# A change to a kernel

A Trainium2 kernel in raw Bass. Each change is traced through the code before it is run; then its result is given, and at the end why.

## The inputs

From the reference program:

~~~python
D_MODEL = 1024
BATCH = 1
SEQ = 512
DEPTH = 2
DEC_BATCH = 8
DEC_SEQ = 16
PAST_LEN = 1024
CHUNK = 64
A_HEADS = 16
A_HEAD_DIM = 64
A_WIDTH = A_HEADS * A_HEAD_DIM
A_DECAY_RANK = 64
A_ICLR_RANK = 64
A_GATE_RANK = 128
A_COLS = 3 * A_WIDTH + A_DECAY_RANK + A_ICLR_RANK + A_GATE_RANK
A_GN_EPS = 64e-5
B_HEADS = 4
B_KEY_DIM = 256
B_VAL_DIM = 512
B_QK_WIDTH = B_HEADS * B_KEY_DIM
B_V_WIDTH = B_HEADS * B_VAL_DIM
B_COLS = 2 * B_QK_WIDTH + 2 * B_V_WIDTH
GATE_COLS = 2 * D_MODEL
IN_COLS = A_COLS + B_COLS + GATE_COLS
FFN_HIDDEN = 4 * D_MODEL
ROPE_BASE = 10000.0
NORM_EPS = 1e-6
kernel_name = 'hybrid_rwkv7_retention_streaming_encoder_step'
_drawn_inputs = setup_inputs
def setup_inputs(seed: int = 0) -> dict:
    key = jax.random.key(seed)
    ks = jax.random.split(key, 32)
    f32 = jnp.float32
    def nrm(i, shape, scale):
        return jax.random.normal(ks[i], shape, f32) * scale
    return {
        'x_prompt': nrm(0, (BATCH, SEQ, D_MODEL), 1.0),
        'x_sample': nrm(1, (DEC_BATCH, DEC_SEQ, D_MODEL), 1.0),
        'state_shift': nrm(2, (DEPTH, DEC_BATCH, A_COLS), 1.0),
        'state_rwkv': nrm(3, (DEPTH, DEC_BATCH, A_HEADS, A_HEAD_DIM, A_HEAD_DIM), 0.3),
        'state_ret': nrm(4, (DEPTH, DEC_BATCH, B_HEADS, B_KEY_DIM, B_VAL_DIM), 0.3),
        'c_prompt': nrm(5, (BATCH, D_MODEL), 1.0),
        'c_sample': nrm(6, (DEC_BATCH, D_MODEL), 1.0),
        'ada_w': nrm(7, (DEPTH, D_MODEL, 6 * D_MODEL), 0.5 * D_MODEL ** -0.5),
        'ada_b': nrm(8, (DEPTH, 6 * D_MODEL), 0.02),
        'norm_pre': 1.0 + nrm(9, (DEPTH, 2, D_MODEL), 0.02),
        'norm_post': 1.0 + nrm(10, (DEPTH, 2, D_MODEL), 0.02),
        'w_in': nrm(11, (DEPTH, D_MODEL, IN_COLS), D_MODEL ** -0.5),
        'a_mu': jax.random.uniform(ks[12], (DEPTH, A_COLS), f32, 0.0, 1.0),
        'a_w0': jax.random.uniform(ks[13], (DEPTH, A_WIDTH), f32, -6.0, -1.0),
        'a_w2': nrm(14, (DEPTH, A_DECAY_RANK, A_WIDTH), 0.1),
        'a_a0': nrm(15, (DEPTH, A_WIDTH), 0.1),
        'a_a2': nrm(16, (DEPTH, A_ICLR_RANK, A_WIDTH), 0.5 * A_ICLR_RANK ** -0.5),
        'a_g2': nrm(17, (DEPTH, A_GATE_RANK, A_WIDTH), A_GATE_RANK ** -0.5),
        'a_kk': 0.85 + nrm(18, (DEPTH, A_WIDTH), 0.05),
        'a_ka': 1.0 + nrm(19, (DEPTH, A_WIDTH), 0.05),
        'a_rk': nrm(20, (DEPTH, A_HEADS, A_HEAD_DIM), 0.1),
        'a_ln_w': 1.0 + nrm(21, (DEPTH, A_WIDTH), 0.02),
        'a_ln_b': nrm(22, (DEPTH, A_WIDTH), 0.02),
        'w_branch_a': nrm(23, (DEPTH, A_WIDTH, D_MODEL), A_WIDTH ** -0.5),
        'w_branch_b': nrm(24, (DEPTH, B_V_WIDTH, D_MODEL), B_V_WIDTH ** -0.5),
        'w_out': nrm(25, (DEPTH, D_MODEL, D_MODEL), D_MODEL ** -0.5),
        'w_ffn_up': nrm(26, (DEPTH, D_MODEL, FFN_HIDDEN), D_MODEL ** -0.5),
        'w_ffn_down': nrm(27, (DEPTH, FFN_HIDDEN, D_MODEL), FFN_HIDDEN ** -0.5),
    }
def setup_inputs(seed=0):
    import zlib
    import numpy as np
    out = dict(_drawn_inputs(seed))
    spreads = {}
    factors = {'norm_post': 4.794, 'a_ln_w': 8.0, 'a_ln_b': 8.0}
    for name, (base, spread) in spreads.items():
        noise = np.random.default_rng([zlib.crc32(name.encode()), seed]).standard_normal(out[name].shape)
        drawn = base * np.exp(spread * noise) if base else spread * noise
        out[name] = __import__('jax').numpy.asarray(drawn.astype(out[name].dtype))
    for name, factor in factors.items():
        out[name] = (out[name] * factor).astype(out[name].dtype)
    return out
~~~

## The kernel

This version passes the check below. Parts that the changes do not touch are left out, as marked.

~~~python
import numpy as np
import concourse.bass as bass
from concourse import mybir
from contextlib import ExitStack
F32 = mybir.dt.float32
F32R = mybir.dt.float32r
ACT = mybir.ActivationFunctionType
ALU = mybir.AluOpType
D = 1024
DEPTH = 2
SEQ, DEC_B, DEC_T, PAST = 512, 8, 16, 1024
TOK = SEQ + DEC_B * DEC_T
HALF = TOK // 2
NBLK = TOK // 128
PB = SEQ // 128
KD = D // 128
A_COLS, B_COLS = 3328, 6144
A_T = A_COLS // 128
PAIRS = 8
RH, RK, RV = 4, 256, 512
# ... lines 21 to 24 left out
NSTREAM = 1 + DEC_B
SCR = 20508
# ... lines 27 to 42 left out
def shape_constants():
# ... lines 44 to 72 left out
    scale = float(RK) ** -0.5
# ... lines 74 to 91 left out
def filler(l, p):
    out = []
    start = number_jobs()[0]
    for i in range(Z_TILES[p]):
        t = sum(Z_TILES[:p]) + i
        out.append((start[l, f"z{p}"] + i, t, t % 12 >= 8))
# ... lines 98 to 103 stand in the diff
    return l * SPILLED + SPILLED - 8 + 2 * h + i
def jobs_of_layer():
    jobs = [("lora", 2, 8, "a"), ("rkv0", 3, 8, "a")]
    for p in range(PAIRS):
        jobs.append((f"z{p}", Z_TILES[p], 8, "a"))
        if p < PAIRS - 1:
            jobs.append((f"rkv{p + 1}", 3, 8, "a"))
        if p % 4 == 3:
            jobs.append((f"ba{p // 4}", 8, 4, "v"))
    jobs.append(("gate0", 8, 8, "a"))
    for h in range(RH):
        jobs.append((f"g{h}", 2, 8, "a"))
        jobs.append((f"bb{h}", 8, 4, "v"))
    jobs.append(("out", 8, 8, "v"))
    for f in range(8):
        jobs.append((f"up{f}", 4, 8, "a"))
        jobs.append((f"down{f}", 8, 4, "v"))
    return jobs
# ... lines 122 to 131 left out
RET_PE = ["tr"] + [f"s{b}" for b in range(NBLK)] + ["sp"] + [f"ss{b}" for b in range(DEC_B)] + ["rn"]
RET_VE = ["rope", "ks"] + [f"p{b}" for b in range(NBLK)] + ["qx"] + [f"ss{b}" for b in range(DEC_B)] + ["var", "y0", "y1", "split0", "split"]
RET_AC = [f"v{b}" for b in range(NBLK)] + ["k", "sp"] + [f"ysq{v}" for v in range(4)] + ["sd", "hi0", "hi1"]
def rw_pe():
    out = ["wi", "ss", "bs"] + [f"t{b}" for b in range(NBLK)] + [f"s{j}" for j in range(2 * NBLK)] + ["z"]
    out += [f"lt{g}" for g in range(3)]
    for lv in range(1, LEVELS):
        out += [f"T{lv}.{g}" for g in rw_groups(lv)]
        out += x_marks(lv)
    out += ["uw", "sT"]
    for c in range(PB):
        out += [f"u{c}"] * (c > 0) + [f"new{c}"]
    return out + ["spo", "su", "y", "snew", "sout", "gn1", "gate", "gn2"]
# ... lines 145 to 159 left out
    return [f"{w}{lv}.{g}" for g in rw_groups(lv) for w in ("X", "XT")[last_level(lv, g):]]
def four(name):
    return [f"{name}.{j}" for j in range(4)]
def pre_marks(tag):
    out = []
    for j in range(5):
        out += [f"hx{tag}.{j}"] * (j < 4) + [f"h{tag}.{j - 1}"] * (j > 0)
    return out
def count_marks(head, rw, ba, ret, tail):
    out = []
    for l in range(DEPTH):
        out += [(l, n) for n in head(l)]
        for p in range(PAIRS):
            out += [(l, "rw", p, n) for n in rw]
        for h in range(RH):
            out += [(l, "rt", h, n) for n in ret]
        out += [(l, n) for n in tail(l)]
# ... lines 177 to 189 stand in the diff
    START, FREED_BY, KT = number_jobs()
    TILES = len(FREED_BY)
# ... lines 192 to 194 left out
    with ExitStack() as ctx:
        def sb(name, cols, dt=F32):
            return ctx.enter_context(nc.sbuf_tensor(name, [128, cols], dt))
        def sem(name):
            return ctx.enter_context(nc.semaphore(name))
        h_hi, h_lo = sb("h_hi", KD * TOK, F32R), sb("h_lo", KD * TOK, F32R)
        r_hi, r_lo = sb("r_hi", 4 * TOK, F32R), sb("r_lo", 4 * TOK, F32R)
        w_raw, w_hi, w_lo = sb("w_raw", 2 * D), sb("w_hi", 2 * D, F32R), sb("w_lo", 2 * D, F32R)
# ... lines 203 to 209 stand in the diff
        acc = sb("acc", KD * TOK)
        scr = sb("scr", SCR)
        ps = ctx.enter_context(nc.psum_tensor("ps", [128, 8, 512], F32))
# ... lines 213 to 215 left out
        R = (tiles(r_hi), tiles(r_lo))
        WR, WH, WL = (b[:].rearrange("p (s k n) -> p s k n", s=2, n=128) for b in (w_raw, w_hi, w_lo))
# ... lines 218 to 224 stand in the diff
        P_W0, P_A0, P_KK, P_KA, P_RK, P_LW, P_LB = (106 + 8 * i for i in range(7))
        def cut(at, cols, n=None):
            v = scr[:, at:at + cols]
# ... lines 228 to 234 stand in the diff
        RS, at3 = cut(at3, TOK)
# ... lines 236 to 242 stand in the diff
        ic, at = cut(at, TOK)
        kk, at = cut(at, TOK)
        bo, at = cut(at, TOK)
        cu, at = cut(at, TOK)
        lam, at = cut(at, TOK)
        t1, at = cut(at, TOK)
        gt = lam
        RM, _ = cut(at - 2 * TOK, 1024, 128)
        x_at = at
        ATR, at = cut(at, NBLK * 512, 512)
        XM, _ = cut(x_at, 2 * NBLK * 128, 128)
        XTM, _ = cut(x_at + 2 * NBLK * 128, 2 * NBLK * 128, 128)
        BKM, _ = cut(x_at, 2048, 128)
        lt_at = at
        LTI, at = cut(at, 2 * NBLK * 128, 128)
        TNS, _ = cut(lt_at, 1024, 128)
        WM, _ = cut(lt_at, 1024, 128)
        ak_at = at
        AKT, at = cut(at, 2 * NBLK * 128, 128)
        STS, _ = cut(ak_at, 1024, 128)
        BRT, at = cut(at, 2 * NBLK * 128, 128)
        KRT, at = cut(at, 2 * NBLK * 128, 128)
        TOKB, at = cut(at, NBLK * 512, 128)
        S, at = cut(at, 128)
        SS, at = cut(at, 128)
        TN, at = cut(at, 128)
        PC, at = cut(at, PB + DEC_B)
        MID, at = cut(at, PB)
        EM, at = cut(at, PB)
        SN, at = cut(at, 1024, 128)
        SPO, at = cut(at, 128)
        assert at <= SCR - 2 * TOK, at
        ZT, _ = cut(SCR - 2 * TOK, 2 * TOK, TOK)
# ... lines 276 to 278 left out
        QKV, at = cut(0, 8 * TOK, TOK)
        Y4 = QKV[:, 4:8]
        YSQ, _ = cut(12 * TOK, 4 * TOK, TOK)
        VG, _ = cut(4 * TOK, 8 * TOK, TOK)
        QX = scr[:, 0:2048].rearrange("p (k b n) -> p k b n", k=2, n=128)
        SG, at = cut(at, 4 * TOK, TOK)
        VT, at = cut(at, NBLK * 512, 512)
        KP, at = cut(at, NBLK * 256, 256)
        PT, at = cut(at, 1280 + 128)
        QD, at = cut(at, 256, 128)
        SR, at = cut(at, 3 * 1024, 1024)
        SPS, at = cut(at, 2 * RV, RV)
        C2, at = cut(at, 2 * TOK + 652 + DEC_T)
        assert at <= SCR - 2 * TOK, at
        RT1, _ = cut(12 * TOK, 2 * TOK, TOK)
# ... lines 294 to 297 left out
        NSR, _ = cut(2 * KD * TOK + 3200, A_COLS)
        SHR, _ = cut(KD * TOK, A_COLS)
        MS, _ = cut(2 * KD * TOK, KD * TOK, TOK)
        G1, _ = cut(KD * TOK, KD * TOK, TOK)
        pe_mark, ve_mark, ac_mark = sem("pe_mark"), sem("ve_mark"), sem("ac_mark")
        ve_order, ac_order = sem("ve_order"), sem("ac_order")
        w_in = [sem("w_in0"), sem("w_in1")]
# ... lines 305 to 317 stand in the diff
        zero_done = sem("zero_done")
        def halves(a):
            return a.rearrange("p (h n) -> p h n", h=2)
        def two_banks(b):
            return ps[:, b:b + 2, 0:HALF]
        w_in_v = io["w_in"].rearrange("l (k p) (c n) -> l c p k n", p=128, n=128)
        up_v = io["w_ffn_up"].rearrange("l (k p) (c n) -> l c p k n", p=128, n=128)
        down_v = io["w_ffn_down"].rearrange("l (f k p) (c n) -> l f c p k n", p=128, k=4, n=128)
# ... lines 326 to 332 stand in the diff
            if name.startswith("rkv"):
                return w_in_v[l, int(name[3:]) + 8 * i]
# ... lines 335 to 340 left out
            if name.startswith("z"):
                h, i = divmod(sum(Z_TILES[:int(name[1:])]) + i, 12)
                base = 26 + 2 * h + i if i < 2 else 34 + 2 * h + i - 2 if i < 4 else 42 + 4 * h + i - 4 if i < 8 else 58 + 4 * h + i - 8
# ... lines 344 to 371 left out
        def wait_mark(eng, which, *key):
            s_, v_ = {"pe": (pe_mark, PEV), "ve": (ve_mark, VEV), "ac": (ac_mark, ACV)}[which]
            eng.wait_ge(s_, v_[key])
        @block.sync
        def _(sp):
            def load_tile(l, name):
                kt = dict((j[0], j[2]) for j in jobs_of_layer())[name]
                def tile(g, i, s):
                    if isinstance(g, int) and g - 4 in spilled:
                        f, place = spilled[g - 4]
                        sp.wait_ge(psum_read_a, freed(g - 3, "a"))
                        sp.dma_start(scratch["z"][place], ZT[:, f % 2]).then_inc(z_out[f % 2], 16)
                    if not isinstance(g, int) or g >= 2:
                        sp.wait_ge(lo_done, g - 1)
                    sp.dma_start(WR[:, s, 0:kt], weight_of(l, name, i)).then_inc(w_in[s], 16)
                job_tiles(sp, l, name, tile, 4 if name[0] == "b" else 2)
            spilled = {}
            for l in range(DEPTH):
                for p in range(PAIRS):
                    for i, (g, place, _) in enumerate(filler(l, p)):
                        spilled[g] = (spill_number(l, p, i), place)
                for h in range(RH):
                    for i in range(2):
                        spilled[START[l, f"g{h}"] + i] = (gate_number(l, h, i), SPILLED - 8 + 2 * h + i)
# ... lines 396 to 423 stand in the diff
                    src = io[nm][l]
                    src = src.rearrange("a b -> (a b)") if len(src.shape) == 2 else src
                    n = src.shape[0] // 128
                    po.dma_start(PR[r0:r0 + n, col:col + 128], src.rearrange("(t n) -> t n", n=128)).then_inc(par_in, 16)
                po.dma_start(lw[0:64, 0:D], io["a_w2"][l]).then_inc(lw_in, 16)
                po.dma_start(lw[64:128, 0:D], io["a_a2"][l]).then_inc(lw_in, 16)
                po.dma_start(lw[:, D:2 * D], io["a_g2"][l]).then_inc(lw_in, 16)
# ... lines 431 to 436 stand in the diff
                po.dma_start(scratch["x"], X).then_inc(x_out, 16)
# ... lines 438 to 441 left out
                for p in range(PAIRS):
# ... lines 443 to 450 left out
                    for q in range(2):
                        sl = slice(64 * q, 64 * q + 64)
                        po.dma_start(SN[sl, :, sl], io["state_rwkv"][l, :, 2 * p + q].rearrange("b v k -> v b k")).then_inc(rw_in, 16)
# ... lines 454 to 460 left out
                po.dma_start(C2[:, 0:2 * TOK], io["const2"][:, 0:2 * TOK]).then_inc(ret_in, 16)
                def queries_and_keys(h):
# ... lines 463 to 466 left out
                    for a, src, n in HEAD_CONSTS:
                        po.dma_start(C2[:, 2 * TOK + a:2 * TOK + a + n], io["const2"][:, src + n * h:src + n * (h + 1)]).then_inc(ret_in, 16)
                queries_and_keys(0)
                for h in range(RH):
# ... lines 471 to 476 left out
                    for b in range(DEC_B):
# ... lines 478 to 480 left out
                        po.dma_start(SR[:, n % 3].rearrange("p (k v) -> p k v", k=2),
                                     io["state_ret"][l, b, h].rearrange("(k p) v -> p k v", p=128)).then_inc(sr_in[n % 3], 16)
                    wait_mark(po, "ac", l, "rt", h, "sp")
# ... lines 484 to 495 left out
                for t in range(KD):
                    po.wait_ge(psum_read_v, freed(START[l, f"bb{RH - 1}"] + t, "v"))
                    po.dma_start(MS[:, t], scratch["m"][:, t]).then_inc(m_in, 16)
                    po.dma_start(G1[:, t], scratch["z"][SPILLED - 8 + t]).then_inc(m_in, 16)
                wait_mark(po, "ve", l, "mg3")
                po.dma_start(X, scratch["x"]).then_inc(x_back, 16)
                wait_mark(po, "ac", l, "nsh")
                po.dma_start(outs[2][l], NSR[0:1, :]).then_inc(sh_out, 16)
                po.dma_start(outs[5][l], NSR[1:NSTREAM, :]).then_inc(sh_out, 16)
            for b in range(NBLK):
                wait_mark(po, "ac", DEPTH - 1, f"o{b}")
# ... lines 507 to 509 left out
            po.wait_ge(sh_out, 32 * DEPTH)
        @block.tensor
        def _(pe):
            mark_n = [0]
            def mark(ins, *key):
                mark_n[0] += 1
                assert PEV[key] == mark_n[0], (key, mark_n)
                ins.then_inc(pe_mark, 1)
            def mm(out, lhsT, rhs, start=True, stop=True):
                return pe.matmul(out, lhsT, rhs, start=start, stop=stop, skip_group_check=True)
            def tr(out, in_):
                n = in_.shape[0]
                return pe.transpose(out, in_, c1[0:n, C_ID:C_ID + n])
# ... lines 523 to 568 left out
            def rwkv(l, p):
# ... lines 570 to 572 left out
                def quarter(i, q):
# ... lines 574 to 577 left out
                    for k in (2 * q, 2 * q + 1):
                        for n_, (w, x) in enumerate(((WH, H[0]), (WH, H[1]), (WL, H[0]))):
# ... lines 580 to 585 stand in the diff
                if p % 4 == 0:
                    psum_clear(START[l, f"z{p}"])
# ... lines 588 to 590 left out
                for hf in range(2):
                    mm(ps[:, 2 + hf, 0:HALF], lw[0:64, ch], ZL[0:64, 0, HALF * hf:HALF * hf + HALF])
# ... lines 593 to 665 left out
                pe.wait_ge(rw_in, 32 * (8 * l + p + 1))
# ... lines 667 to 776 left out
            def norm_sums(l, name, wait, src):
                for j in range(4):
                    wait_mark(pe, "ac", l, f"{wait}.{j}")
                    for i in (2 * j, 2 * j + 1):
                        for hf in range(2):
                            last = mm(ps[:, hf, 0:HALF], ones, src[:, i, HALF * hf:HALF * hf + HALF], i == 0, i == KD - 1)
# ... lines 783 to 799 stand in the diff
                    for b in range(NBLK):
                        if b == 4:
                            wait_mark(pe, "ac", l, "x0")
                        for k in range(KD):
# ... lines 804 to 832 stand in the diff
                wait_mark(pe, "ac", l, "lora")
                pe.wait_ge(lw_in, 48 * (l + 1))
# ... lines 835 to 851 left out
                wait_mark(pe, "ve", l, "varm")
# ... lines 853 to 858 left out
            wait_mark(pe, "ve", DEPTH - 1, "x2")
            for b in range(NBLK):
                if b == 4:
                    wait_mark(pe, "ac", DEPTH - 1, "o0")
# ... lines 863 to 866 left out
        def _(ac):
            mark_n, order_n = [0], [0]
            def do(out, in_, f=ACT.Copy, **kw):
                order_n[0] += 1
                ac.activation(out, in_, f, **kw).then_inc(ac_order, 1)
                ac.wait_ge(ac_order, order_n[0])
            def mark(*key):
                mark_n[0] += 1
                assert ACV[key] == mark_n[0], (key, mark_n)
                ac.sem_inc(ac_mark, 1)
            def split(g, s, kt):
# ... lines 878 to 880 left out
                ac.activation(WH[:, s, 0:kt], WR[:, s, 0:kt], ACT.Copy).then_inc(hi_done, 1)
            def gemm(l, name):
                g0, n, kt = START[l, name], *next((j[1], j[2]) for j in jobs_of_layer() if j[0] == name)
                t0 = 40 * l + (8 + 4 * int(name[2:]) if name[:2] == "up" else 0)
                def tile(g, i, s):
                    par_ = i % 2 if isinstance(i, int) else (s - g0) % 2
                    if FREED_BY[g0] == "a":
                        ac.wait_ge(mm_done, g + 1)
                        src = two_banks(2 * s)
                        if name == "lora":
                            ac.activation(halves(ZL[:, i]), src, ACT.Copy).then_inc(psum_read_a, 1)
                        elif name.startswith("rkv"):
                            ac.activation(halves(RKVZ[:, i]), src, ACT.Copy).then_inc(psum_read_a, 1)
                        elif name == "gate0":
                            if not isinstance(i, int) or i >= 2:
                                ac.wait_ge(tmp_used, i + (t0 - 1))
                            ac.activation(halves(ZT[:, par_]), src, ACT.Sigmoid).then_inc(psum_read_a, 1)
                        else:
                            ac.wait_ge(tmp_used, i + (t0 - 1))
# ... lines 900 to 931 left out
            def norm(l, src, sq, tag, ready=None):
                for j in range(4):
                    two = slice(2 * j, 2 * j + 2)
# ... lines 935 to 940 left out
                mark(l, "sd" + tag)
            def high_part(l, tag, g):
                if g:
                    ac.wait_ge(mm_done, g)
                w = int(tag)
# ... lines 946 to 952 stand in the diff
                W = lambda e, n: wait_mark(ac, e, l, "rw", p, n)
                M = lambda n: mark(l, "rw", p, n)
                col = lambda c: par[:, c + p:c + p + 1]
                tiles_ = filler(l, p)
                def beside(i, q):
                    if q == 3:
                        g, _, gate = tiles_[i]
                        f = spill_number(l, p, i)
# ... lines 961 to 967 stand in the diff
                do(halves(lam), two_banks(2), ACT.Sigmoid, bias=col(P_W0))
                do(halves(ic), two_banks(4), ACT.Sigmoid, bias=col(P_A0))
# ... lines 970 to 972 left out
                do(halves(t1), two_banks(6), ACT.Sqrt)
# ... lines 974 to 1045 left out
                if p == 0 and l:
                    ac.wait_ge(mm_done, START[l, "lora"])
# ... lines 1048 to 1050 left out
            def retention(l, h):
# ... lines 1052 to 1092 left out
                for j in range(2):
                    W("ve", f"y{j}")
# ... lines 1095 to 1129 stand in the diff
                wait_mark(ac, "ve", l, "h0.3")
                gemm(l, "lora")
                wait_mark(ac, "ve", l, "lora")
                do(ZL[0:64, 0], ZL[0:64, 0], ACT.Tanh)
                do(ZL[:, 1], ZL[:, 1], ACT.Sigmoid)
                mark(l, "lora")
# ... lines 1136 to 1157 left out
                norm(l, X, S1, "1", lambda j: wait_mark(ac, "ve", l, f"xm.{j}"))
# ... lines 1159 to 1165 left out
            wait_mark(ac, "ve", DEPTH - 1, "x2")
            ac.wait_ge(sh_out, 32 * DEPTH)
            for b in range(NBLK):
                wait_mark(ac, "pe", DEPTH - 1, f"o{b}")
# ... lines 1170 to 1172 left out
        def _(ve):
# ... lines 1174 to 1178 left out
            tt = lambda o, a, b, op: after(ve.tensor_tensor(o, a, b, op))
            ts = lambda o, a, s1, s2, o0, o1=ALU.bypass: after(ve.tensor_scalar(o, a, s1, s2, o0, o1) if s2 is not None else ve.tensor_scalar(o, a, s1, None, o0))
            stt = lambda o, a, s, b, o0, o1: after(ve.scalar_tensor_tensor(o, a, s, b, o0, o1))
            MUL_, ADD, SUB = ALU.mult, ALU.add, ALU.subtract
            def mark(*key):
                mark_n[0] += 1
                assert VEV[key] == mark_n[0], (key, mark_n)
                ve.sem_inc(ve_mark, 1)
# ... lines 1187 to 1196 left out
            def gemm(l, name, beside=None):
# ... lines 1198 to 1203 left out
                def tile(g, i, s):
                    par_ = i % 2 if isinstance(i, int) else (s - g0) % 2
                    src = two_banks(2 * s)
                    if name[:2] in ("ba", "bb", "ou", "do"):
# ... lines 1208 to 1211 left out
                        else:
                            ve.wait_ge(psum_read_v, i + (freed(g0, "v") - 7))
                            ve.tensor_tensor(dst, src, dst, ADD).then_inc(psum_read_v, 1)
# ... lines 1215 to 1246 left out
            def by_stream(a):
                return a[:, :, SEQ:TOK].rearrange("p k (b t) -> p k b t", t=DEC_T)
            def of_stream(w):
                return w[:, :, 1:NSTREAM, None].to_broadcast([128, 2, DEC_B, DEC_T])
            def pre_norm(l, tag, w, pe_name):
                variance(l, tag, pe_name)
                for j in range(5):
# ... lines 1254 to 1260 stand in the diff
                        wait_mark(ve, "ac", l, f"hi{tag}.{j - 1}")
                        two = slice(2 * j - 2, 2 * j)
                        tt(H[1][:, two], S1[:, two], H[0][:, two].bitcast(F32), SUB)
                        mark(l, f"h{tag}.{j - 1}")
            def post_norm(l, tag, w, pe_name, done):
                variance(l, tag, pe_name)
                for j in range(4):
# ... lines 1268 to 1275 stand in the diff
            def token_shift(z, t):
                after(ve.tensor_copy(NSH[:, t, 0:1], z[:, SEQ - 1:SEQ]))
                after(ve.tensor_copy(NSH[:, t, 1:NSTREAM], z[:, SEQ + DEC_T - 1:TOK:DEC_T]))
                tt(t1[:, 1:TOK], z[:, 0:TOK - 1], z[:, 1:TOK], SUB)
                ts(t1[:, 0:1], z[:, 0:1], -1.0, None, MUL_)
                tt(t1[:, SEQ:TOK:DEC_T], PSH[:, t], z[:, SEQ:TOK:DEC_T], SUB)
# ... lines 1282 to 1432 left out
            def rope(l, h):
                def begin():
                    ve.wait_ge(qk_in, 16 * (RH * l + h + 1))
                    ve.wait_ge(ret_in, 16 * ((RH * l + h + 1) * len(HEAD_CONSTS) + l + 1))
                yield begin
                for j in (0, 2):
                    x1, x2 = QKV[:, j], QKV[:, j + 1]
                    yield lambda x1=x1, x2=x2: tt(RT1[:, 0], x2, sinT, MUL_)
                    yield lambda x1=x1, x2=x2: tt(RT1[:, 1], x1, sinT, MUL_)
                    yield lambda x1=x1, x2=x2: tt(x1, x1, cosT, MUL_)
                    yield lambda x1=x1, x2=x2: tt(x2, x2, cosT, MUL_)
                    yield lambda x1=x1, x2=x2: tt(x1, x1, RT1[:, 0], SUB)
                    yield lambda x1=x1, x2=x2: tt(x2, x2, RT1[:, 1], ADD)
# ... lines 1446 to 1450 left out
            def retention(l, h):
# ... lines 1452 to 1483 left out
                for j in range(2):
                    two = slice(2 * j, 2 * j + 2)
                    tt(Y4[:, two], Y4[:, two], SG[:, two], MUL_)
                    M(f"y{j}")
                for j in range(2):
                    two = slice(2 * j, 2 * j + 2)
                    W("ac", f"hi{j}")
# ... lines 1491 to 1507 stand in the diff
                ve.wait_ge(psum_read_a, freed(START[l, "rkv0"], "a"))
                token_shift(ZL[:, 0], 24)
                token_shift(ZL[:, 1], 25)
                mark(l, "lora")
# ... lines 1512 to 1531 left out
                ve.wait_ge(m_in, 32 * KD * (l + 1))
                ve.wait_ge(psum_read_v, freed(START[l, "out"], "v"))
                def low_part(j):
                    wait_mark(ve, "ac", l, f"mh{j}")
                    tt(H[1][:, 2 * j:2 * j + 2], ACC[:, 2 * j:2 * j + 2], H[0][:, 2 * j:2 * j + 2].bitcast(F32), SUB)
                    mark(l, f"ms{j}")
                for j in range(4):
                    two = slice(2 * j, 2 * j + 2)
                    tt(ACC[:, two], ACC[:, two], G1[:, two], MUL_)
                    tt(ACC[:, two], ACC[:, two], MS[:, two], ADD)
                    mark(l, f"mg{j}")
# ... lines 1543 to 1548 stand in the diff
                pre_norm(l, "1", 1, "n1")
                for f in range(8):
                    gemm(l, f"up{f}")
                    gemm(l, f"down{f}")
                post_norm(l, "f", 1, "ffn", "x2")
_INS = ['x_prompt', 'x_sample', 'state_shift', 'state_rwkv', 'state_ret', 'c_prompt', 'c_sample', 'ada_w', 'ada_b', 'norm_pre',
# ... lines 1555 to 1558 left out
def program(nc, shapes):
    io = {n: nc.dram_tensor(f"in_{n}_dram", s, F32, kind="ExternalInput").ap() for n, s in shapes.items()}
# ... lines 1561 to 1573 left out
~~~

## The check

Each version is built for the chip and then run in the instruction-level simulator with its race detector on. The run must end, and the outputs must be finite and agree with the reference within bounds. A version can fail by a data race, a semaphore race, a deadlock, NaN or inf, wrong values, a read of memory that it has not written, or a refusal by the build. The simulator fills memory that was never written with NaN and refuses most reads of bytes that still belong to an earlier tile.

## Change 1, to the kernel above

~~~diff
--- before.py
+++ after.py
@@ -98,6 +98,19 @@
     if p < PAIRS - 1:
         out += [(start[l, f"rkv{p + 1}"] + i, Z_ALL + 3 * p + i, False) for i in range(3)]
     return out
+ADA_FIRST = 16
+ADA_RING = 5
+ADA_PAIRS = 4
+def ada_order(l):
+    return [(l, t) for t in range(ADA_FIRST, 48)] + [(l + 1, t) for t in range(ADA_FIRST) if l + 1 < DEPTH]
+def ada_before(l):
+    return sum(len(ada_order(i)) for i in range(l))
+def ada_beside(l, p, i):
+    if p >= ADA_PAIRS:
+        return []
+    sizes = [len(filler(l, j)) for j in range(ADA_PAIRS)]
+    at, whole, n = sum(sizes[:p]) + i, sum(sizes), len(ada_order(l))
+    return list(range(n * at // whole, n * (at + 1) // whole))
 def spill_number(l, p, i):
     return l * SPILLED + sum(Z_TILES[:p]) + 3 * p + i
 def gate_number(l, h, i):
@@ -177,13 +190,13 @@
     assert len(set(out)) == len(out)
     return {k: n + 1 for n, k in enumerate(out)}
 def marks_pe():
-    return count_marks(lambda l: ["par", "ct"] + [f"x{b}" for b in range(NBLK)] * (l == 0) + ["shr", "n0"], rw_pe(), 0, RET_PE,
+    return count_marks(lambda l: ["par"] + (["ct"] + [f"x{b}" for b in range(NBLK)]) * (l == 0) + ["shr", "n0"], rw_pe(), 0, RET_PE,
                        lambda l: ["nsh", "mix", "n1", "ffn"] + [f"o{b}" for b in range(NBLK)] * (l == DEPTH - 1))
 def marks_ve():
     return count_marks(lambda l: ["mod", "var0"] + pre_marks("0") + ["lora"], rw_ve(), 0, RET_VE,
-                       lambda l: ["mg0", "mg1", "ms0", "mg2", "ms1", "mg3", "ms2", "ms3", "varm"] + four("xm") + ["x1", "var1"] + pre_marks("1") + ["varf"] + four("xf") + ["x2"])
+                       lambda l: ["mg0", "mg1", "ms0", "mg2", "ms1", "mg3", "ms2", "ms3", "mod2", "varm"] + four("xm") + ["x1", "var1"] + pre_marks("1") + ["varf"] + four("xf") + ["x2"])
 def marks_ac():
-    return count_marks(lambda l: ["silu", "par", "ct"] + [f"x{b}" for b in range(NBLK)] * (l == 0) + ["mod"] + four("sq0") + ["sd0"] + four("hi0") + ["lora"],
+    return count_marks(lambda l: ["silu"] * (l == 0) + ["par"] + (["ct"] + [f"x{b}" for b in range(NBLK)] + ["mod"]) * (l == 0) + four("sq0") + ["sd0"] + four("hi0") + ["lora"],
                        rw_ac(), 0, RET_AC,
                        lambda l: ["mh0", "mh1", "mh2", "mh3", "nsh"] + four("sqm") + ["sdm"] + four("sq1") + ["sd1"] + four("hi1") + four("sqf") + ["sdf"] + [f"o{b}" for b in range(NBLK)] * (l == DEPTH - 1))
 def build(nc, io, outs, scratch):
@@ -203,7 +216,8 @@
         c1 = sb("c1", NC1)
         par = sb("par", 162)
         mod = sb("mod", 48 * NSTREAM)
-        mulp = sb("mulp", 4 * 8 * NSTREAM)
+        modn = sb("modn", ADA_FIRST * NSTREAM)
+        ctb = sb("ctb", 8 * NSTREAM)
         nsh = sb("nsh", A_T * NSTREAM)
         psh = sb("psh", A_T * DEC_B)
         lw = sb("lw", 2 * D)
@@ -218,7 +232,10 @@
         ACC = tiles(acc)
         ident, bones, ones = c1[:, C_ID:C_ID + 128], c1[:, C_BD:C_BD + 128], c1[:, C_ONE:C_ONE + 128]
         MOD = mod[:].rearrange("p (t s) -> p t s", s=NSTREAM)
-        MUL = mulp[:].rearrange("p (w t s) -> p w t s", w=4, s=NSTREAM)
+        MODN = modn[:].rearrange("p (t s) -> p t s", s=NSTREAM)
+        CT = ctb[:].rearrange("p (k s) -> p k s", s=NSTREAM)
+        def scale_of(w):
+            return MOD[:, (8, 16, 32, 40)[w]:(16, 24, 40, 48)[w]]
         NSH = nsh[:].rearrange("p (t s) -> p t s", s=NSTREAM)
         PSH = psh[:].rearrange("p (t s) -> p t s", s=DEC_B)
         P_ADA, P_PRE, P_POST, P_MU = 0, 48, 64, 80
@@ -228,7 +245,6 @@
             return (v.rearrange("p (t n) -> p t n", n=n) if n else v), at + cols
         X, at = cut(0, KD * TOK, TOK)
         S1, at = cut(at, KD * TOK, TOK)
-        AW, _ = cut(at, 2 * 4096)
         XR, at2 = cut(at, NBLK * D, D)
         TM, at3 = cut(at, 2 * TOK, TOK)
         FT, at3 = cut(at3, 2 * TOK, TOK)
@@ -236,7 +252,13 @@
         at4 = 2 * KD * TOK + 8192
         PR, at4 = cut(at4, 256)
         CR, at4 = cut(at4, D)
-        CT, at4 = cut(at4, 8 * NSTREAM, NSTREAM)
+        def first_ada(c):
+            if c % 3 == 0:
+                return [(0, 8, acc[:, 0:4096])]
+            if c == 1:
+                return [(0, 6, scr[:, 2 * KD * TOK + NBLK * D:2 * KD * TOK + NBLK * D + 3072]), (6, 8, acc[:, 4096:5120])]
+            return [(0, 8, scr[:, 2 * KD * TOK:2 * KD * TOK + 4096])]
+        ADAW = acc[:].rearrange("p (r k n) -> p r k n", r=ADA_RING, n=128)
         ZL, at = cut(0, 2 * TOK, TOK)
         RKVZ, at = cut(at, 3 * TOK, TOK)
         r_b, k_b, v_b = RKVZ[:, 0], RKVZ[:, 1], RKVZ[:, 2]
@@ -305,13 +327,14 @@
         hi_done, lo_done, mm_done = sem("hi_done"), sem("lo_done"), sem("mm_done")
         psum_read_a, psum_read_v = sem("psum_read_a"), sem("psum_read_v")
         tmp_used, relu_done, sq_done, up_sq = sem("tmp_used"), sem("relu_done"), sem("sq_done"), sem("up_sq")
-        const_in, par_in, ada_in, x_in, ret_in, rw_in, lw_in, m_in, x_back = (
-            sem("const_in"), sem("par_in"), [sem("ada_in0"), sem("ada_in1")], sem("x_in"), sem("ret_in"), sem("rw_in"),
+        const_in, par_in, x_in, ret_in, rw_in, lw_in, m_in, x_back = (
+            sem("const_in"), sem("par_in"), sem("x_in"), sem("ret_in"), sem("rw_in"),
             sem("lw_in"), sem("m_in"), sem("x_back"))
         sr_in = [sem(f"sr_in{i}") for i in range(3)]
         sr_out = [sem(f"sr_out{i}") for i in range(3)]
         shr_in = sem("shr_in")
-        ada_used, ada_row, ada_turned = sem("ada_used"), sem("ada_row"), sem("ada_turned")
+        c_in, ada_first, ada_first_used = sem("c_in"), [sem(f"ada_first{c}") for c in range(4)], sem("ada_first_used")
+        ada_in, ada_read = [sem(f"ada_in{r}") for r in range(ADA_RING)], sem("ada_read")
         z_out, z_in, qk_in, vg_in = [sem("z_out0"), sem("z_out1")], sem("z_in"), sem("qk_in"), sem("vg_in")
         x_out, m_out, rw_out, sh_out, y_out, kp_out = (
             sem("x_out"), sem("m_out"), sem("rw_out"), sem("sh_out"), sem("y_out"), sem("kp_out"))
@@ -326,7 +349,8 @@
         ba_v = io["w_branch_a"].rearrange("l (f k p) (c n) -> l f c p k n", p=128, k=4, n=128)
         bb_v = io["w_branch_b"].rearrange("l (f k p) (c n) -> l f c p k n", p=128, k=4, n=128)
         out_v = io["w_out"].rearrange("l (k p) (c n) -> l c p k n", p=128, n=128)
-        ada_v = io["ada_w"].rearrange("l (k p) (c n) -> l c p k n", p=128, n=512)
+        ada_v = io["ada_w"].rearrange("l (k p) (c n) -> l c p k n", p=128, n=128)
+        ada_wide = io["ada_w"].rearrange("l (k p) (c n) -> l c p k n", p=128, n=512)
         def weight_of(l, name, i):
             if name == "lora":
                 return w_in_v[l, 24 + i]
@@ -396,28 +420,25 @@
             sp.dma_start(c1[:], io["const1"]).then_inc(const_in, 16)
             sp.dma_start(XR[:, 0:PB], io["x_prompt"][0].rearrange("(b p) n -> p b n", p=128)).then_inc(x_in, 16)
             sp.dma_start(XR[:, PB], io["x_sample"].rearrange("b t n -> (b t) n")).then_inc(x_in, 16)
+            for c in range(4):
+                if c == 2:
+                    load_tile(0, "lora")
+                    wait_mark(sp, "pe", 0, "x4")
+                if c == 3:
+                    sp.wait_ge(ada_first_used, 1)
+                for k0, k1, place in first_ada(c):
+                    sp.dma_start(place.rearrange("p (k n) -> p k n", n=512), ada_wide[0, c, :, k0:k1]).then_inc(ada_first[c], 16)
             for l in range(DEPTH):
-                load_tile(l, "lora")
-                if l:
-                    wait_mark(sp, "ve", l - 1, "x2")
-                    sp.wait_ge(sh_out, 32 * l)
-                else:
-                    wait_mark(sp, "pe", l, "x4")
-                for n in range(12):
-                    m = 12 * l + n
-                    if m >= 2:
-                        sp.wait_ge(ada_used, m - 1)
-                    sp.dma_start(AW[:, 4096 * (n % 2):4096 * (n % 2) + 4096].rearrange("p (k n) -> p k n", k=8), ada_v[l, n]
-                                 ).then_inc(ada_in[n % 2], 16)
-                for name, *_ in jobs_of_layer()[1:]:
+                for name, *_ in jobs_of_layer()[l == 0:]:
                     load_tile(l, name)
         @block.gpsimd
         def _(po):
             for l in range(DEPTH):
                 if l:
                     wait_mark(po, "ve", l - 1, "mg3")
-                po.dma_start(CR[0:1, :], io["c_prompt"]).then_inc(par_in, 16)
-                po.dma_start(CR[1:NSTREAM, :], io["c_sample"]).then_inc(par_in, 16)
+                if l == 0:
+                    po.dma_start(CR[0:1, :], io["c_prompt"]).then_inc(c_in, 16)
+                    po.dma_start(CR[1:NSTREAM, :], io["c_sample"]).then_inc(c_in, 16)
                 rows = [(0, "ada_b", 0), (48, "norm_pre", 0), (64, "norm_post", 0), (80, "a_mu", 0)]
                 rows += [(8 * j, nm, 128) for j, nm in enumerate(["a_w0", "a_a0", "a_kk", "a_ka", "a_rk", "a_ln_w", "a_ln_b"])]
                 for r0, nm, col in rows:
@@ -431,6 +452,8 @@
                 if l:
                     wait_mark(po, "ve", l - 1, "x2")
                     wait_mark(po, "pe", l - 1, "ffn")
+                else:
+                    po.wait_ge(ada_first_used, 4)
                 po.dma_start(SHR[0:DEC_B, :], io["state_shift"][l]).then_inc(shr_in, 16)
                 if l == 0:
                     wait_mark(po, "ac", 0, "x4")
@@ -580,6 +603,12 @@
                             for hf in range(2):
                                 last = mm(ps[:, hf, 0:HALF], w[:, g % 2, k], x[:, k, HALF * hf:HALF * hf + HALF],
                                           start=(k == 0 and n_ == 0), stop=(k == 7 and n_ == 2))
+                    if q == 2:
+                        for j, n in enumerate(ada_beside(l, p, i)):
+                            r = (ada_before(l) + n) % ADA_RING
+                            pe.wait_ge(ada_in[r], 16 * ((ada_before(l) + n) // ADA_RING + 1))
+                            for k in range(KD):
+                                mm(ps[:, 1, HALF + NSTREAM * j:HALF + NSTREAM * (j + 1)], ADAW[:, r, k], CT[:, k], False, k == KD - 1)
                     if q == 3:
                         last.then_inc(mm_done, 1)
                 point = part_of(l, p, quarter)
@@ -783,17 +812,17 @@
                 mark(last, l, name)
             pe.wait_ge(const_in, 16)
             for l in range(DEPTH):
-                pe.wait_ge(par_in, 13 * 16 * (l + 1))
+                pe.wait_ge(par_in, 11 * 16 * (l + 1))
                 if l:
                     wait_mark(pe, "ve", l - 1, "varf")
                 tr(ps[:, 0, 0:106], PR[0:106, 0:128])
                 last = tr(ps[:, 0, 106:162], PR[0:56, 128:256])
                 mark(last, l, "par")
-                wait_mark(pe, "ac", l, "silu")
-                for k in range(KD):
-                    last = tr(ps[:, 2, NSTREAM * k:NSTREAM * k + NSTREAM], CR[0:NSTREAM, 128 * k:128 * k + 128])
-                mark(last, l, "ct")
                 if l == 0:
+                    wait_mark(pe, "ac", l, "silu")
+                    for k in range(KD):
+                        last = tr(ps[:, 2, NSTREAM * k:NSTREAM * k + NSTREAM], CR[0:NSTREAM, 128 * k:128 * k + 128])
+                    mark(last, l, "ct")
                     pe.wait_ge(x_in, 32)
                     wait_mark(pe, "ac", l, "par")
                     wait_mark(pe, "ac", l, "ct")
@@ -804,29 +833,20 @@
                             last = tr(ps[:, 2 * (b % 4) + k // 4, 128 * (k % 4):128 * (k % 4) + 128], XR[:, b, 128 * k:128 * k + 128])
                         mark(last, l, f"x{b}")
                     wait_mark(pe, "ac", l, "x4")
+                    for c in range(4):
+                        pe.wait_ge(ada_first[c], 16 * len(first_ada(c)))
+                        for j in range(4):
+                            t = 4 * c + j
+                            for k0, k1, place in first_ada(c):
+                                a = place.rearrange("p (k n) -> p k n", n=512)
+                                for k in range(k0, k1):
+                                    last = mm(ps[:, 5, NSTREAM * t:NSTREAM * t + NSTREAM], a[:, k - k0, 128 * j:128 * j + 128], CT[:, k], k == 0, k == KD - 1)
+                        last.then_inc(ada_first_used, 1)
                 wait_mark(pe, "ac", l, "par")
-                wait_mark(pe, "ac", l, "ct")
-                for n in range(13):
-                    m = 12 * l + n
-                    if n < 12:
-                        pe.wait_ge(ada_in[n % 2], 16 * (6 * l + n // 2 + 1))
-                        if n >= 2:
-                            pe.wait_ge(ada_row, m - 1)
-                        a = AW[:, 4096 * (n % 2):4096 * (n % 2) + 4096].rearrange("p (k n) -> p k n", k=8)
-                        for k in range(KD):
-                            last = mm(ps[0:NSTREAM, 5 + n % 2, :], CT[:, k], a[:, k], k == 0, k == KD - 1)
-                        last.then_inc(ada_used, 1)
-                    if n:
-                        pe.wait_ge(ada_row, m)
-                        for j in range(4):
-                            t = 4 * (n - 1) + j
-                            last = tr(ps[:, 7, NSTREAM * t:NSTREAM * t + NSTREAM], CR[0:NSTREAM, 512 * ((n - 1) % 2) + 128 * j:512 * ((n - 1) % 2) + 128 * j + 128])
-                        last.then_inc(ada_turned, 1)
                 pe.wait_ge(shr_in, 16 * (l + 1))
                 for t in range(A_T):
                     last = tr(ps[:, 2, 8 * t:8 * t + 8], SHR[0:DEC_B, 128 * t:128 * t + 128])
                 mark(last, l, "shr")
-                wait_mark(pe, "ac", l, "mod")
                 norm_sums(l, "n0", "sq0", S1)
                 gemm(l, "lora", [(l, f"h0.{j}") for j in range(4)])
                 gemm(l, "rkv0")
@@ -946,7 +966,7 @@
                 for j in range(4):
                     wait_mark(ac, "ve", l, f"hx{tag}.{j}")
                     for t in (2 * j, 2 * j + 1):
-                        do(S1[:, t, 0:SEQ], S1[:, t, 0:SEQ], ACT.Identity, scale=MUL[:, 2 * w, t, 0:1], bias=MOD[:, 24 * w + t, 0:1])
+                        do(S1[:, t, 0:SEQ], S1[:, t, 0:SEQ], ACT.Identity, scale=scale_of(2 * w)[:, t, 0:1], bias=MOD[:, 24 * w + t, 0:1])
                     do(H[0][:, 2 * j:2 * j + 2], S1[:, 2 * j:2 * j + 2])
                     mark(l, f"hi{tag}.{j}")
             def rwkv(l, p):
@@ -961,7 +981,12 @@
                         if f >= 2:
                             ac.wait_ge(z_out[f % 2], 16 * (f // 2))
                         ac.wait_ge(mm_done, g + 1)
+                        for j, n in enumerate(ada_beside(l, p, i)):
+                            to, t = ada_order(l)[n]
+                            ac.activation((MODN if to > l else MOD)[:, t], ps[:, 1, HALF + NSTREAM * j:HALF + NSTREAM * (j + 1)], ACT.Copy).then_inc(ada_read, 1)
                         ac.activation(halves(ZT[:, f % 2]), two_banks(0), ACT.Silu if gate else ACT.Copy).then_inc(psum_read_a, 1)
+                        for n in ada_beside(l, p, i):
+                            load_ada(l, n + ADA_RING)
                         split_next(g, g % 2)
                 point = part_of(l, p, beside)
                 W("pe", "wi")
@@ -1095,35 +1120,37 @@
                     do(R[0][:, 2 * j:2 * j + 2], Y4[:, 2 * j:2 * j + 2])
                     M(f"hi{j}")
                 gate(1)
+            def load_ada(l, n):
+                if n < len(ada_order(l)):
+                    r = (ada_before(l) + n) % ADA_RING
+                    ac.dma_start(ADAW[:, r], ada_v[ada_order(l)[n]]).then_inc(ada_in[r], 16)
             split(0, 0, 8)
             split(1, 1, 8)
             for l in range(DEPTH):
-                ac.wait_ge(par_in, 13 * 16 * (l + 1))
-                do(CR[0:NSTREAM, :], CR[0:NSTREAM, :], ACT.Silu)
-                mark(l, "silu")
+                if l == 0:
+                    ac.wait_ge(c_in, 32)
+                    do(CR[0:NSTREAM, :], CR[0:NSTREAM, :], ACT.Silu)
+                    mark(l, "silu")
                 wait_mark(ac, "pe", l, "par")
                 do(par[:], ps[:, 0, 0:162])
                 mark(l, "par")
-                wait_mark(ac, "pe", l, "ct")
-                do(CT, ps[:, 2, 0:72].rearrange("p (k s) -> p k s", s=NSTREAM))
-                mark(l, "ct")
+                if l == 0:
+                    wait_mark(ac, "pe", l, "ct")
+                    do(CT, ps[:, 2, 0:72].rearrange("p (k s) -> p k s", s=NSTREAM))
+                    mark(l, "ct")
                 if l == 0:
                     for b in range(NBLK):
                         wait_mark(ac, "pe", l, f"x{b}")
                         do(X[:, :, 128 * b:128 * b + 128], ps[:, 2 * (b % 4):2 * (b % 4) + 2, :].rearrange("p a (t n) -> p (a t) n", n=128))
                         mark(l, f"x{b}")
-                for n in range(12):
-                    m = 12 * l + n
-                    ac.wait_ge(ada_used, m + 1)
-                    if n >= 2:
-                        ac.wait_ge(ada_turned, m - 1)
-                    do(CR[0:NSTREAM, 512 * (n % 2):512 * (n % 2) + 512], ps[0:NSTREAM, 5 + n % 2, :])
-                    ac.sem_inc(ada_row, 1)
-                ac.wait_ge(ada_turned, 12 * (l + 1))
-                do(mod[:], ps[:, 7, 0:432])
-                mark(l, "mod")
                 wait_mark(ac, "pe", l, "shr")
                 do(psh[:], ps[:, 2, 0:208])
+                if l == 0:
+                    ac.wait_ge(ada_first_used, 4)
+                    do(mod[:, 0:ADA_FIRST * NSTREAM], ps[:, 5, 0:ADA_FIRST * NSTREAM])
+                    mark(l, "mod")
+                for n in range(ADA_RING):
+                    load_ada(l, n)
                 norm(l, X, S1, "0")
                 high_part(l, "0", START[l, "lora"])
                 ac.wait_ge(x_out, 16 * (l + 1))
@@ -1254,7 +1281,7 @@
                     if j < 4:
                         two = slice(2 * j, 2 * j + 2)
                         tt(S1[:, two], X[:, two], RS[:, None, :].to_broadcast([128, 2, TOK]), MUL_)
-                        tt(by_stream(S1[:, two]), by_stream(S1[:, two]), of_stream(MUL[:, 2 * w, two]), MUL_)
+                        tt(by_stream(S1[:, two]), by_stream(S1[:, two]), of_stream(scale_of(2 * w)[:, two]), MUL_)
                         tt(by_stream(S1[:, two]), by_stream(S1[:, two]), of_stream(MOD[:, 24 * w + 2 * j:24 * w + 2 * j + 2]), ADD)
                         mark(l, f"hx{tag}.{j}")
                     if j:
@@ -1268,8 +1295,8 @@
                     two = slice(2 * j, 2 * j + 2)
                     tt(S1[:, two], S1[:, two], RS[:, None, :].to_broadcast([128, 2, TOK]), MUL_)
                     for t in (2 * j, 2 * j + 1):
-                        stt(X[:, t, 0:SEQ], S1[:, t, 0:SEQ], MUL[:, 2 * w + 1, t, 0:1], X[:, t, 0:SEQ], MUL_, ADD)
-                    tt(by_stream(S1[:, two]), by_stream(S1[:, two]), of_stream(MUL[:, 2 * w + 1, two]), MUL_)
+                        stt(X[:, t, 0:SEQ], S1[:, t, 0:SEQ], scale_of(2 * w + 1)[:, t, 0:1], X[:, t, 0:SEQ], MUL_, ADD)
+                    tt(by_stream(S1[:, two]), by_stream(S1[:, two]), of_stream(scale_of(2 * w + 1)[:, two]), MUL_)
                     tt(by_stream(X[:, two]), by_stream(X[:, two]), by_stream(S1[:, two]), ADD)
                     mark(l, f"x{tag}.{j}")
                 mark(l, done)
@@ -1491,17 +1518,19 @@
                     tt(R[1][:, two], Y4[:, two], R[0][:, two].bitcast(F32), SUB)
                     M("split" if j else "split0")
                 split_next(START[l, f"g{h}"] + 1, 1 - START[l, f"g{h}"] % 2)
+            def ada_bias(t0, t1):
+                return par[:, P_ADA + t0:P_ADA + t1, None].to_broadcast([128, t1 - t0, NSTREAM])
+            def norm_weight(base, w):
+                return par[:, base + 8 * w:base + 8 * w + 8, None].to_broadcast([128, KD, NSTREAM])
             split(0, 0, 8)
             split(1, 1, 8)
             ve.wait_ge(const_in, 16)
             for l in range(DEPTH):
-                wait_mark(ve, "ac", l, "mod")
-                tt(MOD, MOD, par[:, P_ADA:P_ADA + 48, None].to_broadcast([128, 48, NSTREAM]), ADD)
-                for w in range(2):
-                    npre = par[:, P_PRE + 8 * w:P_PRE + 8 * w + 8, None].to_broadcast([128, KD, NSTREAM])
-                    npost = par[:, P_POST + 8 * w:P_POST + 8 * w + 8, None].to_broadcast([128, KD, NSTREAM])
-                    stt(MUL[:, 2 * w], MOD[:, 24 * w + 8:24 * w + 16], 1.0, npre, ADD, MUL_)
-                    tt(MUL[:, 2 * w + 1], MOD[:, 24 * w + 16:24 * w + 24], npost, MUL_)
+                if l == 0:
+                    wait_mark(ve, "ac", l, "mod")
+                wait_mark(ve, "ac", l, "par")
+                tt(MOD[:, 0:ADA_FIRST], MODN if l else MOD[:, 0:ADA_FIRST], ada_bias(0, ADA_FIRST), ADD)
+                stt(scale_of(0), scale_of(0), 1.0, norm_weight(P_PRE, 0), ADD, MUL_)
                 mark(l, "mod")
                 pre_norm(l, "0", 0, "n0")
                 gemm(l, "lora")
@@ -1543,6 +1572,12 @@
                     if j:
                         low_part(j - 1)
                 low_part(3)
+                ve.wait_ge(ada_read, ada_before(l + 1))
+                tt(MOD[:, ADA_FIRST:48], MOD[:, ADA_FIRST:48], ada_bias(ADA_FIRST, 48), ADD)
+                tt(scale_of(1), scale_of(1), norm_weight(P_POST, 0), MUL_)
+                stt(scale_of(2), scale_of(2), 1.0, norm_weight(P_PRE, 1), ADD, MUL_)
+                tt(scale_of(3), scale_of(3), norm_weight(P_POST, 1), MUL_)
+                mark(l, "mod2")
                 gemm(l, "out")
                 ve.wait_ge(x_back, 16 * (l + 1))
                 post_norm(l, "m", 0, "mix", "x1")
~~~

### Trace

1. Hunks in order.
   - New helpers: `ada_order`, `ada_before`, `ada_beside`.
   - Mark lists: `ct`, `silu` and `mod` (AC) only at l=0, and new VE `mod2`.
   - Buffers: `mulp` goes, `modn` (144 columns) and `ctb` (72) come. `scale_of` points into `MOD`. `AW` goes; `first_ada` uses `acc` and `scr`. `ADAW` is a five-slot ring in `acc`.
   - Semaphores: `c_in`, `ada_first[4]`, `ada_first_used`, `ada_in[5]` and `ada_read` replace the old ones.
   - SP: first ada loads; the per-layer AW loop leaves with its waits.
   - Pool: `CR` only at l=0, and an extra wait before `SHR`.
   - PE: ada products in bank 1 beside the filler, and in bank 5 at l=0.
   - AC: copies to `MOD`/`MODN`, ring DMAs, order of `psh` and `mod`.
   - VE: bias and scales split in two parts.

2. Do the mark orders agree? PE at l=0: par, ct, x0..x4, shr, n0; at l=1: par, shr, n0. AC at l=0: silu, par, ct, x's, mod, sq0. VE `mod2` is marked after `low_part(3)` and before `varm`. All match. `par_in` gets 4+7=11 increments of 16, against `11 * 16 * (l + 1)`; `c_in` gets 32.

3. First ada places. `XR` is 10240..15360. For c=1, 3072 columns from 15360 end at 18432, where `PR` begins, and two more k rows go to `acc[4096:5120]`. c=0 takes `acc[0:4096]`; c=3 takes it again behind `sp.wait_ge(ada_first_used, 1)`. c=2 overlays `XR` behind PE `x4`. PE waits 16 or, for c=1, 32, the full count. `RS` at 12800 overlaps c=2, but VE writes it only after PE `n0`. These places are ordered.

4. Bank 5: t=0 writes columns 0..8, t=15 writes 135..143. Each group opens at k==0 and ends before the next opens, also across the c=1 split (k 0..5, then 6..7). The Trainium skill's page "PSUM — Partial Sum Buffer" says a start clears bits, not data, so finished columns survive. AC reads after `ada_first_used` 4. PE's later work before AC's mod mark is `shr` in bank 2 and then norm sums that wait for `sq0`.

5. Bank 1 beside the filler: every ada product has `start=False`. Could k=0 add onto stale data? The tile's q=0 issues `start=(k == 0 and n_ == 0)` into bank 1, clearing bits of the whole bank in all four quadrants. At q=2, column 320+9j has a clear bit, so k=0 overwrites and k=1..7 add. The next tile clears again. The values are right. AC reads after `mm_done`, whose increment comes at q=3, later in PE order. The ada copy precedes the activation that raises `psum_read_a`, on AC's FIFO.

6. Ring: idx 0..4 load first, into slots 0..4 of 1024 columns, total 5120. idx 5 goes to slot 0 after idx 0 was read; PE waits 32 there. A middle one, idx 23, has slot 3 and waits 80. The last of layer 0, idx 47, has slot 2 and waits 160. Layer 1 begins at idx 48 in slot 3, waiting 160; its previous increments are idx 3..43, nine of them, 144. The last, idx 79, has slot 4 and waits 256. `n + ADA_RING` beyond the order issues nothing. `ada_beside` partitions the whole range by integer division, so `ada_read` reaches 48 and 80, as VE asks.

7. Is `acc` free? At l=0 AC loads after `ada_first_used` 4. At l=1 it loads after PE `shr`, which needs `shr_in`, issued after VE `x2` and PE `ffn`. `ba0` writes `ACC` after products that follow all of pair 3 on PE. The printed lines show no conflict.

8. `MOD`: VE adds bias to 0..16 first, then 16..48 before `gemm(l, "out")`. The scales are 8:16, 16:24, 32:40 and 40:48, disjoint from the shifts 0:8 and 24:32. At l=1, `MODN` is complete since VE's wait for 48. AC's later writes to `MOD[16:48]` follow `x2`. Operands are fp32, three-dimensional and equal in shape, with one PSUM input at most.

9. PE no longer waits for AC `mod` and, at l=1, `ct`. Bank 0 is covered by AC `par`. Bank 2, read into `psh`, is next written in lora behind VE `h0`, which needs the squares AC makes after `psh`. That is ordered.

10. Waits that left with the AW loop: `wait_mark(sp, "ve", l - 1, "x2")` and `sp.wait_ge(sh_out, 32 * l)`. The first is replaced through `shr_in`. Who covers the second? At the tail of layer 0 Pool issues `po.dma_start(outs[2][l], NSR[0:1, :])` and the rows 1..8, both raising `sh_out`. `NSR` is scr 13440..16768.

11. Layout of rwkv in the same `scr`: ZL ends at 1280, RKVZ at 3200, six TOK buffers at 7040, ATR 9600, LTI 10880, AKT 12160, BRT 13440, KRT 14720, TOKB 17280. So KRT and much of TOKB lie over `NSR`. Layer 1 pair 0 writes them on all paths.

12. Is there a chain from `sh_out` to those writes? Before the change: SP wait 32, AW DMA, `ada_in`, PE, `ada_used`, AC, and so everything in layer 1. After it, printed waits on `sh_out` are only Pool's `32 * DEPTH` and AC's `32 * DEPTH`, both after layer 1. `shr_in` comes from a later DMA on Pool's queue, as does `x_out`. The page "DMA: Bandwidth & Descriptors" says nothing orders DMAs across the 16 engines, and the completion semaphore is the ordering available. So the layer-0 reads of `NSR` have no ordering with the layer-1 writes of KRT/TOKB.

13. Could an unseen line close it? Pool's lines 438 to 441 and the rwkv bodies are left out, and a wait could stand there. In the earlier version the SP wait already served that purpose. In time the DMA ends long before, during the FFN, so values would remain right; only the missing order would be reported.

14. Weighing: arithmetic, ring, bits and marks hold. The one fault met is the unordered pair of `NSR` reads by the output DMAs and layer 1's scratch writes, a data race. The forecast is a race report, with doubt left by unprinted waits and by how strictly the detector treats one DMA queue.

Verdict before the run: it fails with a data race (chance of passing: 42 in 100).

### Result

The version passed the check. It also gave the right result on a Trainium2 chip.

## Why change 1 passed

A near version deadlocked:

~~~text
DeadlockException: Deadlock detected!
simulate(): machine quiescent with 27 timeline(s) still parked — deadlock:
  core 0 I-1995: parked on SemWait { wait: SyncWait { sync_type: semaphore, id: 136, ant_name: Some("ada_first_used"), wait_mode: sem_ge_imm, wait_value: Some(4), wait_reg: None }, receive_overhead_ns: 8 }
  core 0 I-2535: parked on SemWait { wait: SyncWait { sync_type: semaphore, id: 102, ant_name: Some("ac_mark"), wait_mode: sem_ge_imm, wait_value: Some(1), wait_reg: None }, receive_overhead_ns: 29 }
[cut]
~~~

From that version to this one:

~~~diff
--- before.py
+++ after.py
@@ -423,4 +423,5 @@
             for c in range(4):
                 if c == 2:
+                    load_tile(0, "lora")
                     wait_mark(sp, "pe", 0, "x4")
                 if c == 3:
@@ -429,5 +430,5 @@
                     sp.dma_start(place.rearrange("p (k n) -> p k n", n=512), ada_wide[0, c, :, k0:k1]).then_inc(ada_first[c], 16)
             for l in range(DEPTH):
-                for name, *_ in jobs_of_layer():
+                for name, *_ in jobs_of_layer()[l == 0:]:
                     load_tile(l, name)
         @block.gpsimd
~~~

The riskiest place is SP's start-up order. SP waits for PE mark `x4` before the c == 2 load, because that load overlays `XR`. PE reaches `x4` only after AC has marked `silu`. AC reaches `silu` only after its two opening calls `split(0, 0, 8)` and `split(1, 1, 8)`, which read `WR`. SP fills `WR` in `load_tile(0, "lora")`. Tiles 0 and 1 skip `sp.wait_ge(lo_done, g - 1)`, so that call needs nothing from AC.

`load_tile(0, "lora")` therefore has to stand before `wait_mark(sp, "pe", 0, "x4")`, and `jobs_of_layer()[l == 0:]` keeps it from running twice. The near version loaded lora only after the c loop, which closes the cycle SP, PE, AC, SP.

Its message fits. The wait on `ac_mark` for 1 is likely PE's wait for `silu`, the first AC mark. The wait on `ada_first_used` for 4 is likely Pool's before `SHR`, since PE never reached the first ada products. AC's own wait is cut from the message; likely it is on `w_in`. The deciding rule is in the code: SP runs its waits and DMA starts in program order, so a load behind a wait cannot feed the work that this wait depends on.

The trace in hindsight. Step 3 took `load_tile(0, "lora")` out of its reading of the c loop: it checked only that the places were ordered, and no step asked whether SP's wait for `x4` could end. Following `x4` back to `silu`, then to AC's opening `split` calls, would have shown the risk and its closing line.

The forecast rested on step 12. That no printed wait on `sh_out` precedes layer 1's writes over `NSR` is correct, and so are the layout numbers of step 11. The last sentence of step 12, that the reads of `NSR` have no ordering with the writes of KRT/TOKB, goes further than those printed lines: a wait could stand in the lines left out. Step 14 then turned the absence of a printed wait into an expected race report, although step 13 had left that open. The detector reported nothing; whether an ordering wait or its treatment of the Pool queue explains this is not pinned by the run. The right chip result does not prove that order either. By the skill page on DMA, queue order alone, with no wait for a later DMA's completion, would not supply it.

The recounts in steps 2 and 6 hold: 11 increments, 48 and 80 reads, waits of 80, 160 and 256.

To carry over. When a DMA queue's start-up sequence is rearranged, follow each wait on it back through the other engines and check that every load they need first is issued before that wait.
